# A change to a kernel

A Trainium2 kernel in raw Bass. Each change is traced through the code before it is run; then its result is given, and at the end why.

## The inputs

From the reference program:

~~~python
D_MODEL = 1024
BATCH = 1
SEQ = 512
DEPTH = 2
HEAD_DIM = 64
MLA_HEADS = 8
MLA_NOPE = 64
MLA_ROPE = 32
MLA_V = 64
MLA_Q_LORA = 384
MLA_KV_LORA = 256
ROPE_THETA = 10000.0
SWA_HEADS = 8
SWA_KV_HEADS = 2
SWA_WINDOW = 128
REL_BUCKETS = 32
REL_MAX_DIST = 128
FOX_HEADS = 16
D_FF = 4 * D_MODEL
D_PLE = 256
BLOCK_Q = 128
DN_ALPHA = (2 * DEPTH) ** 0.25
DN_BETA = (8 * DEPTH) ** -0.25
NORM_EPS = 1e-5
NEG_INF = -1e30
N_EVEN = (DEPTH + 1) // 2
N_ODD = DEPTH // 2
EVEN_SPLIT = (MLA_Q_LORA, MLA_KV_LORA, MLA_ROPE, SWA_HEADS * HEAD_DIM,
              SWA_KV_HEADS * HEAD_DIM, SWA_KV_HEADS * HEAD_DIM)
EVEN_IN = MLA_Q_LORA + MLA_KV_LORA + MLA_ROPE + (SWA_HEADS + 2 * SWA_KV_HEADS) * HEAD_DIM
EVEN_MIX = MLA_HEADS * MLA_V + SWA_HEADS * HEAD_DIM
ODD_SPLIT = (FOX_HEADS * HEAD_DIM, FOX_HEADS * HEAD_DIM, FOX_HEADS * HEAD_DIM, FOX_HEADS)
ODD_IN = 3 * FOX_HEADS * HEAD_DIM + FOX_HEADS
ODD_MIX = FOX_HEADS * HEAD_DIM
DEPTH_2 = 1
GLA_HEADS = 4
GLA_DK = 64
def setup_inputs(seed=0):
    out = dict(first_inputs(seed))
    for name, value in second_inputs(seed + 1).items():
        if name != "x":
            out[name + "_2"] = value
    return out
def setup_inputs(seed=0):
    import zlib
    import numpy as np
    out = dict(_drawn_inputs(seed))
    spreads = {}
    factors = {'ev_q_norm': 8.0,
     'ev_kv_norm': 8.0,
     'ev_sinks': 32.602,
     'ple_b_gate': 7.487,
     'b_gate_2': 8.0,
     'gla_norm_g_2': 7.882,
     'norm2_g_2': 4.797,
     'norm_f_g_2': 22.575,
     'rel_bias': 3.003}
    for name, (base, spread) in spreads.items():
        noise = np.random.default_rng([zlib.crc32(name.encode()), seed]).standard_normal(out[name].shape)
        drawn = base * np.exp(spread * noise) if base else spread * noise
        out[name] = __import__('jax').numpy.asarray(drawn.astype(out[name].dtype))
    for name, factor in factors.items():
        out[name] = (out[name] * factor).astype(out[name].dtype)
    return out
~~~

## The kernel

This version passes the check below. Parts that the changes do not touch are left out, as marked.

~~~python
from contextlib import ExitStack
import numpy as np
import concourse.bass as bass
from concourse import mybir
F32 = mybir.dt.float32
F32R = mybir.dt.float32r
ALU = mybir.AluOpType
ACT = mybir.ActivationFunctionType
P = 128
S = 512
T = S // P
D = 1024
KD = D // P
# ... lines 14 to 21 left out
HD = 64
MLA_H, SWA_H, FOX_H = 8, 8, 16
# ... lines 24 to 30 left out
GLA_H, DK, DV, GCH = 4, 64, 128, 64
NCH = S // GCH
RANK = 16
# ... lines 34 to 38 left out
FIRST, CHUNKS = {}, 0
for _name, _n in STAGES:
    FIRST[_name] = CHUNKS
    CHUNKS += _n
CAUSAL_AT = [0, 128, 384, 768]
WINDOW_AT = [0, 128, 384, 640]
CAUSAL_S = [(0, 0), (2, 0), (0, 128), (1, 0)]
WINDOW_S = [(0, 0), (0, 128), (1, 0), (1, 256)]
CAUSAL_ORDER = [(3, 1), (0, 3), (2, 3), (1, 4)]
WINDOW_ORDER = [(0, 2), (1, 2), (2, 4), (3, 4)]
CAUSAL_T = [0, 512, 1024, 896]
WINDOW_T = [0, 256, 512, 768]
# ... lines 51 to 53 left out
FOX0 = 16
def kind_of(h):
    return "mla" if h < MLA_H else "swa" if h < FOX0 else "fox"
def block_order(kind):
    return WINDOW_ORDER if kind == "swa" else CAUSAL_ORDER
def item_slot(h):
    return h % 2 if h < MLA_H else h // 2 % 2
def prob_slots(h):
    return 3 if h < FOX0 else 4
def staged_count(h):
    return 2 * h if h < MLA_H else 2 * (MLA_H + (h - MLA_H) // 2)
# ... lines 65 to 72 stand in the diff
    def __call__(self, instruction):
        self.n += 1
        instruction.then_inc(self.sem, 1)
        self.engine.wait_ge(self.sem, self.n + self.extra)
    def mark(self, instruction):
        self.n += 1
        instruction.then_inc(self.sem, 1)
    def settled(self):
        self.engine.wait_ge(self.sem, self.n + self.extra)
    def stand(self):
        self.n += 1
        self.engine.sem_inc(self.sem, 1)
# ... lines 85 to 95 left out
def program(nc, d, out):
    ctx = ExitStack()
    with ctx:
        def sb(name, shape, dt=F32, at=ctx):
            return at.enter_context(nc.sbuf_tensor(name, shape, dt))
        def sem(name):
            return ctx.enter_context(nc.semaphore(name))
        X = sb("X", [P, T, D])
        XTH = sb("XTH", [P, KD, S], F32R)
        XTL = sb("XTL", [P, KD, S], F32R)
# ... lines 106 to 108 left out
        IDENT = sb("IDENT", [P, P])
# ... lines 110 to 115 left out
        GAINS = sb("GAINS", [P, 7, KD])
        BIASES = sb("BIASES", [P, 4, KD])
        ONE = sb("ONE", [P, 1])
        MV = sb("MV", [P, T, 2])
        STD = sb("STD", [P, T])
        RSTD = sb("RSTD", [P, T])
        MN = sb("MN", [P, 4, T])
        SM = sb("SM", [P, 4, T])
        ES = sb("ES", [P, 4, T])
        NB = sb("NB", [P, 4, T])
        PS = ctx.enter_context(nc.psum_tensor("PS", [P, 8, S], F32))
        PSF = PS[:, :, :].rearrange("p b n -> p (b n)")
# ... lines 128 to 148 left out
        gates.close()
        attend = ExitStack()
        AQH = sb("AQH", [P, 2, S], F32R, at=attend)
# ... lines 152 to 161 stand in the diff
        KM = sb("KM", [P, MLA_H, S], at=first)
        VM = sb("VM", [P, T, 512], at=first)
        QS = sb("QS", [P, T, S], at=first)
        KS = sb("KS", [P, S], at=first)
        VS = sb("VS", [P, T, P], at=first)
        BIAS = sb("BIAS", [P, SWA_H, 2 * P], at=first)
        GAIN = sb("GAIN", [P, 5], at=first)
        SINK = sb("SINK", [P, SWA_H], at=first)
# ... lines 170 to 176 left out
        QF = sb("QF", [P, KD, S], at=second)
        KF = sb("KF", [P, KD, S], at=second)
        VF = sb("VF", [P, T, D], at=second)
# ... lines 180 to 182 left out
        CTOK = sb("CTOK", [P, T, RANK], at=second)
# ... lines 184 to 192 left out
        YN = HT[:, 16:24, :].rearrange("p (t k) n -> p t (k n)", t=T)
# ... lines 194 to 253 left out
        def probs(h):
            return (PB1 if h < FOX0 else PB2)[:, h % prob_slots(h), :]
# ... lines 256 to 258 left out
        chunk_used = sem("chunk_used")
# ... lines 260 to 282 left out
        staged = sem("staged")
        vstaged = sem("values_staged")
        scored = sem("scored")
        masked = sem("masked")
# ... lines 287 to 301 stand in the diff
        gates_z = sem("fgate_z")
        gates_log = sem("fgate_log")
# ... lines 304 to 346 left out
        pool_own = sem("pool_own")
        block = ctx.enter_context(nc.Block())
# ... lines 349 to 362 stand in the diff
                if j >= RAW:
                    sp.wait_ge(lo_split, j - RAW + 1 + RAW * i)
                sp.dma_start(RW[:, j % RAW, :], d["stream"][RAW * i + j]).then_inc(landed[j % RAW], 16)
            for j in range(RAW):
                if j >= 2:
# ... lines 368 to 381 stand in the diff
                sp.dma_start(out[:, t, :], X[:, t, :]).then_inc(out_stored, 16)
            sp.wait_ge(out_stored, 16 * T)
        @block.gpsimd
        def _(pool):
            own = Order(pool, pool_own)
            def cut(i, j):
                pool.wait_ge(landed[j % RAW], 16 * (j // RAW + 1) + 16 * i)
                if j >= WS:
                    pool.wait_ge(chunk_used, j - WS + 1 + RAW * i)
                pool.sem_inc(hi_split, 1)
                pool.tensor_scalar(WH[:, j % WS, :], RW[:, j % RAW, :], 1.0, 1.0,
                                   ALU.mult, ALU.mult).then_inc(hi_split, 1)
                pool.wait_ge(hi_split, 2 * (j + 1) + 2 * RAW * i)
                pool.tensor_tensor(WL[:, j % WS, :], RW[:, j % RAW, :], WH[:, j % WS, :].bitcast(F32),
                                   ALU.subtract).then_inc(lo_split, 1)
# ... lines 397 to 407 stand in the diff
                stage(AKH[0:96, s, :], AKL[0:96, s, :], KM[0:96, h, :], staged)
            def stage_pair(s, q, k):
# ... lines 410 to 416 stand in the diff
            over_chunks(pool, RAW, FIRST["out0"] + WS - 1, cut)
            pool.wait_ge(plain_out, 4)
# ... lines 419 to 422 left out
            stage_values(0, VM[:, :, 0:P])
            for h in range(16):
                if h % 2 == 0 and h >= 6 and h < 14:
                    pool.wait_ge(scored, 4 * (h + 1) if h == 6 else 4 * h)
                    stage_pair(h // 2 % 2 ^ 1, QS[:, (h - 6) // 2, :], KS[:, :])
                elif h < 6:
                    pool.wait_ge(scored, 4 * (h + 1))
                    stage_mla(h + 2)
                if h % 2 == 0 and h >= 2:
                    if h >= 4:
                        pool.wait_ge(o_ready, h - 2)
                    p = h // 2
                    stage_values(p % 2, VM[:, :, p * P:(p + 1) * P] if p < 4 else VS[:, :, :])
            over_chunks(pool, FIRST["out0"] + WS - 1, FIRST["out1"] + WS - 1, cut)
            pool.wait_ge(evac, E_FOX - 2)
# ... lines 438 to 473 stand in the diff
            def mm(o, a, b, start, stop):
                return pe.matmul(o, a, b, start=start, stop=stop)
            def mm3(o, ah, al, bh, bl, start, stop):
                mm(o, ah, bh, start, False)
                mm(o, ah, bl, False, False)
                return mm(o, al, bh, False, stop)
            def chunk(c, r=0, ready=True):
                if ready:
                    pe.wait_ge(lo_split, c + 1 + r)
            def features(c, bank, r=0, new=0, freed=None, steps=None):
                columns, k_tiles = (0, P, 2 * P, 3 * P), KD
                for k in range(k_tiles):
# ... lines 486 to 496 left out
                    if k % 2:
                        x.then_inc(chunk_used, 1)
# ... lines 499 to 518 left out
            def wide(c, r, h, l, first, order=(0, 1, 2, 3), late=None):
                chunk(c, r)
                for t in order:
                    if late and t == order[2]:
                        pe.wait_ge(*late)
                    x = wide_tile(t, c, h, l, first, False)
                x.then_inc(chunk_used, 1)
            def wide_tile(t, c, h, l, first, last):
                ts = slice(t * P, (t + 1) * P)
                for n in range(2):
                    w = slice(UNIT * n, UNIT * (n + 1))
                    x = mm3(PS[:, 2 * t + n, :], h[:, ts], l[:, ts],
                            WH[:, c % WS, w], WL[:, c % WS, w], first, last)
                return x
            def wide_end(c, a, b, parts_ready=None):
                chunk(c)
                for t in (0, 1):
                    wide_tile(t, c, *a, False, False)
                if parts_ready:
                    pe.wait_ge(hs_ready, parts_ready)
                for t in range(T):
                    if t >= 2:
                        wide_tile(t, c, *a, False, False)
                    if t == 0:
                        h, l = b
                        pe.wait_ge(hi_split, 2 * (c + 2))
                        for n in range(2):
                            w = slice(UNIT * n, UNIT * (n + 1))
                            mm(PS[:, n, :], h[:, 0:P], WH[:, (c + 1) % WS, w], False, False)
                            mm(PS[:, n, :], l[:, 0:P], WH[:, (c + 1) % WS, w], False, False)
                        chunk(c + 1)
                        for n in range(2):
                            w = slice(UNIT * n, UNIT * (n + 1))
                            x = mm(PS[:, n, :], h[:, 0:P], WL[:, (c + 1) % WS, w], False, True)
# ... lines 553 to 571 stand in the diff
                    k0 = max(0, i - 1) * P if kind == "swa" else 0
                    n = (i + 1) * P - k0
                    bank, col = (WINDOW_S if kind == "swa" else CAUSAL_S)[i]
                    q = slice(i * P, (i + 1) * P)
                    o = PS[:, bank, col:col + n]
                    x = mm3(o, AQH[rows, s, q], AQL[rows, s, q], AKH[rows, s, k0:k0 + n],
                            AKL[rows, s, k0:k0 + n], True, kind != "fox")
# ... lines 579 to 591 stand in the diff
                    for kb in range(k0, i + 1):
                        o = 3 * S + to[kb] + P * (i - kb)
# ... lines 594 to 627 stand in the diff
                    if kind and t < T - 1:
                        pe.wait_ge(centred, 3 * n + t + 1)
                    elif kind:
# ... lines 631 to 633 left out
                    src = YN[:, t, :] if kind == "rms" else X[:, t, :]
# ... lines 635 to 753 left out
            for n in range(6):
# ... lines 755 to 764 left out
                if n % 2:
                    x.then_inc(chunk_used, 1)
            pe.wait_ge(evac, 4)
            pe.wait_ge(plain_out, 1)
            chunk(FIRST["kn"])
            for k in range(2):
                for m in range(4):
                    w = slice(UNIT * k + P * m, UNIT * k + P * (m + 1))
                    x = mm3(PS[:, m, :], WH[:, FIRST["kn"] % WS, w], WL[:, FIRST["kn"] % WS, w],
                            CTH[:, 3 + k, :], CTL[:, 3 + k, :], k == 0, k == 1)
            x.then_inc(chunk_used, 1)
            pe.wait_ge(evac, 5)
# ... lines 777 to 788 stand in the diff
            block_end(0, "out0", "up0", "down0", 8, 0, 32, 0)
            boundary(1)
            embedding(FIRST["ple0"], 0, 3)
            boundary(2)
            chunk0 = FIRST["fox"]
# ... lines 794 to 824 left out
            pe.wait_ge(evac, 9)
            tokens(chunk0 + 16, 0)
# ... lines 827 to 841 stand in the diff
            boundary(5)
            c = FIRST["gla"]
            features(c, 0, new=7)
            def low_rank(_):
                pe.wait_ge(evac, 13)
                pe.wait_ge(gla_prep, 1)
                for k in range(KD):
                    x = mm3(PS[:, 2, :], TWH[:, k, :], TWL[:, k, :], XTH[:, k, :], XTL[:, k, :],
# ... lines 850 to 868 left out
            def score(t):
# ... lines 870 to 872 left out
                for h in range(GLA_H):
                    rows, p = slice(DK * (h % 2), DK * (h % 2 + 1)), h // 2
# ... lines 875 to 879 left out
            def key_values(t):
# ... lines 881 to 883 left out
                for e in range(2):
                    rows = slice(GCH * e, GCH * (e + 1))
# ... lines 886 to 927 left out
        def _(ve):
            own = Order(ve, ve_own)
            M, A, SUB, MAX, MIN = ALU.mult, ALU.add, ALU.subtract, ALU.max, ALU.min
            def spread(ap, n, at=1):
                shape = list(ap.shape)
                return ap.unsqueeze(at).to_broadcast(shape[:at] + [n] + shape[at:])
# ... lines 934 to 977 left out
            ve.wait_ge(chunk_used, FIRST["uq"])
            ve.tensor_scalar(QS[:, 2:4, :], PS[:, 0:2, :], -HD ** -0.5, None, M)
            ve.tensor_scalar(QS[:, 0:2, :], PS[:, 6:8, :], -HD ** -0.5, None, M).then_inc(evac, 1)
            for f in range(5):
                ve.wait_ge(lat_hi, f + 1)
                ve.scalar_tensor_tensor(CTL[:, f, :], PS[:, 2 + f, :], GAIN[:, f:f + 1],
                                        CTH[:, f, :].bitcast(F32), M, SUB).then_inc(lat_lo, 1)
            for half in range(2):
                ve.wait_ge(chunk_used, FIRST["uq"] + 2 + half)
# ... lines 987 to 993 left out
                own(ve.tensor_tensor(QM[HD:96, hs, :], QM[HD:96, hs, :], ROT[HD:96, :, :], A))
            ve.wait_ge(chunk_used, FIRST["out0"])
            ve.wait_ge(plain_out, 3)
            for n, (hi, lo, src) in enumerate(((AQH, AQL, QM), (AKH, AKL, KM))):
                if n:
                    ve.wait_ge(plain_out, 4)
                own(ve.tensor_copy(hi[0:96, 0, :], src[0:96, 0, :]))
# ... lines 1001 to 1021 stand in the diff
                    bank, col = (WINDOW_S if kind == "swa" else CAUSAL_S)[i]
                    init = 3e38
                    if kind == "mla":
                        other = MASKROW[:, S - n:S]
                    elif kind == "swa":
                        g = swa_head(h)
# ... lines 1028 to 1087 stand in the diff
                layer = kind == "layer"
                def residual(t):
                    if add:
                        if t < T - 1:
                            ve.wait_ge(tile_done, 3 * added[0] + t + 1)
                        else:
                            ve.wait_ge(chunk_used, end)
                        a = ALPHA if layer else 1.0
                        if layer:
                            own(ve.scalar_tensor_tensor(X[:, t, :], X[:, t, :], a, PSF[:, D * t:D * (t + 1)],
                                                        M, A, accum_out=MV[:, t, 0:1]))
                            ve.tensor_scalar(MV[:, t, 0:1], MV[:, t, 0:1], -1.0 / D, None,
                                             M).then_inc(var_ready, 1)
                        else:
                            ve.scalar_tensor_tensor(X[:, t, :], X[:, t, :], a, PSF[:, D * t:D * (t + 1)],
                                                    M, A).then_inc(var_ready, 1)
                def scale(t):
# ... lines 1105 to 1107 left out
                def normed_tile(t):
                    x, scale_t, done = X[:, t, :], RSTD[:, t:t + 1], last_centred if t == T - 1 else centred
                    if layer:
                        ve.tensor_scalar(x, x, MV[:, t, 0:1], scale_t, A, M).then_inc(done, 1)
# ... lines 1112 to 1231 left out
            def pad_parts(hi, lo, src, done):
# ... lines 1233 to 1235 left out
                ve.tensor_tensor(lo[:, :, 0:RANK], src[:, :, :], hi[:, :, 0:RANK].bitcast(F32), SUB).then_inc(done, 1)
# ... lines 1237 to 1239 left out
            ve.wait_ge(chunk_used, c + 4)
            ve.tensor_scalar(QF[:, 0:4, :], PS[:, 0:4, :], -HD ** -0.5, None, M).then_inc(evac, 1)
# ... lines 1242 to 1249 left out
            ve.scalar_tensor_tensor(LF[:, :], LZ[:, :], 0.0, LA[:, :], MIN, SUB).then_inc(gates_log, 1)
            ve.wait_ge(chunk_used, c + 8)
            ve.tensor_scalar(QF[:, 4:8, :], PS[:, 4:8, :], -HD ** -0.5, None, M).then_inc(evac, 1)
            ve.wait_ge(gates_sum, 1)
            ve.tensor_copy(CC_ROWS[:, :], PS[0:RANK, 4, :]).then_inc(gates_rows, 1)
            ve.tensor_copy(CTOK[:, :, :].rearrange("p t h -> p (t h)"), PS[:, 5, 0:T * RANK]).then_inc(gates_rows, 1)
            ve.wait_ge(chunk_used, c + 12)
            ve.tensor_copy(KF[:, 0:4, :], PS[:, 0:4, :]).then_inc(evac, 1)
            ve.wait_ge(chunk_used, c + 16)
            ve.tensor_copy(KF[:, 4:8, :], PS[:, 4:8, :]).then_inc(evac, 1)
# ... lines 1260 to 1283 stand in the diff
            boundary(4, FIRST["ple1"])
            embedding(FIRST["ple1"], 1)
# ... lines 1286 to 1295 left out
            ve.wait_ge(chunk_used, c + 4)
# ... lines 1297 to 1306 left out
            ve.wait_ge(chunk_used, c + 8)
# ... lines 1308 to 1348 left out
            def states(t):
                ve.wait_ge(gla_kv, t + 1)
                for e in range(2):
# ... lines 1352 to 1358 left out
                    for p in range(2):
                        for j in range(2):
                            rows, w = slice(DK * j, DK * (j + 1)), slice(DV * j, DV * (j + 1))
# ... lines 1362 to 1422 left out
        def _(act):
            own = Order(act, act_own)
            F = ACT
# ... lines 1426 to 1440 left out
            for j in range(4):
                w = slice(2 * j, 2 * j + 2)
                act.wait_ge(xs_landed[j], 16)
                act.copy(XTH[:, w, :], XS[:, w, :]).then_inc(xt_hi, 1)
# ... lines 1445 to 1451 left out
            act.activation(CSTD[:, :], CMV[:, :, 1], F.Sqrt, bias=EPS[:, 0:1]).then_inc(lat_std, 1)
            for f in range(5):
                act.wait_ge(lat_turned, f + 1)
                act.activation(CTH[:, f, :], PS[:, 2 + f, :], F.Copy, scale=GAIN[:, f:f + 1]).then_inc(lat_hi, 1)
            for half in range(2):
                b = slice(4 * half, 4 * half + 4)
                act.wait_ge(chunk_used, FIRST["uq"] + 2 + half)
                act.activation(QM[0:HD, b, :], PS[0:HD, b, :], F.Copy, scale=-MLA_SCALE).then_inc(plain_out, 1)
# ... lines 1460 to 1471 stand in the diff
                    p = probs(h)[:, at[i]:at[i + 1]]
                    act.activation(p, p, F.Exp, bias=bias[:, s, i:i + 1], scale=-1.0,
                                   accum_out=SM[:, s, i:i + 1]).then_inc(expd, 1)
# ... lines 1475 to 1512 stand in the diff
                if BOUND[b][1] == "layer":
                    load(G[:, 1, :], d["bias_vecs"][n:n + 1, :].to_broadcast([P, D]), vec_landed)
            def boundary(b):
# ... lines 1516 to 1526 left out
                def copy_out(t, ks=slice(0, KD)):
                    act.wait_ge(x_turned, 4 * b + t + 1)
                    src = PSF[:, D * t:D * (t + 1)].rearrange("p (k n) -> p k n", k=KD)
                    act.copy(YT[:, ks, t * P:(t + 1) * P], src[:, ks, :]).then_inc(yt_copied, 1)
# ... lines 1531 to 1535 left out
                if b < 7:
                    copy_out(T - 2)
                    copy_out(T - 1, slice(0, KD // 2))
                    if kind:
                        act.wait_ge(yt_copied, 5 * b + 4)
                        for k in range(1, KD):
# ... lines 1542 to 1545 left out
                            if layer:
                                x = act.activation(y, y, F.Identity, bias=BIASES[:, n, k:k + 1],
                                                   scale=GAINS[:, n, k:k + 1])
# ... lines 1549 to 1553 left out
            def embedding_inputs(layer, tiles_split):
                act.wait_ge(hs_ready, tiles_split)
                load(ER[:, :, :], d["pt"][layer], gate_landed)
                load(BG[:, :], d["gate_bias"][layer:layer + 1, :].to_broadcast([P, D]), gate_landed)
            def embedding(layer):
                for half in range(2):
# ... lines 1560 to 1566 stand in the diff
            vectors(1)
            embedding_inputs(0, 32)
# ... lines 1569 to 1573 left out
            load(BF[:, :], d["b_forget"].to_broadcast([P, RANK]), fox_landed)
            load(STEPS[:, :], d["steps"], fox_landed)
            act.wait_ge(gates_z, 3)
            own(act.activation(LA[:, :], LA[:, :], F.Exp, scale=-1.0))
# ... lines 1578 to 1594 stand in the diff
            vectors(4)
            embedding_inputs(1, 64)
# ... lines 1597 to 1606 left out
            act.activation(GA[:, :, :], GA[:, :, :], F.Ln, bias=1.0).then_inc(gla_act, 1)
            act.wait_ge(chunk_used, FIRST["gla"] + 12)
            for t in range(T):
                act.activation(GG[:, t, :], PS[:, t, :], F.Silu).then_inc(mix_out, 1)
            act.wait_ge(gla_prep, 5)
            ends = BT[:, :, :].rearrange("p f (n c) -> p f n c", c=GCH)[:, :, :, GCH - 1]
            act.activation(QI[:, :, :], BT[:, :, :], F.Exp).then_inc(gla_act, 1)
            act.activation(DEC[:, :, :], ends, F.Exp)
            act.activation(KI[:, :, :], BT[:, :, :], F.Exp, scale=-1.0).then_inc(gla_act, 1)
            act.activation(KK[:, :, :], KK[:, :, :], F.Exp).then_inc(gla_act, 1)
            def copy_banks(o, chunks):
                act.wait_ge(chunk_used, chunks)
# ... lines 1619 to 1661 left out
def stream_of(i):
# ... lines 1663 to 1665 left out
    pairs = lambda v, ax: np.take(v, [j for p in range(4) for j in (p, p + 4)], axis=ax)
# ... lines 1667 to 1716 left out
def kernel(**inputs):
# ... lines 1718 to 1725 left out
    arrays["xt"] = tiled(i["x"][0].T)
# ... lines 1727 to 1746 left out
    rows = nc.dram_tensor("bias_rows", (P, SWA_H, 3 * P), F32, kind="Internal").ap()
# ... lines 1748 to 1751 left out
    d["gate_rows"] = nc.dram_tensor("gate_rows", (RANK, S), F32, kind="Internal").ap()
# ... lines 1753 to 1756 left out
~~~

## The check

Each version is built for the chip and then run in the instruction-level simulator with its race detector on. The run must end, and the outputs must be finite and agree with the reference within bounds. A version can fail by a data race, a semaphore race, a deadlock, NaN or inf, wrong values, a read of memory that it has not written, or a refusal by the build. The simulator fills memory that was never written with NaN and refuses most reads of bytes that still belong to an earlier tile. The race detector takes semaphore waits and drains, with what follows from them, as order. Queue order serves between TensorE's matmuls and transposes, except in the row-tile case below; on another engine it does not order a compute instruction's write after an earlier compute instruction's read, whatever the distance. It also counts as data races, when nothing orders them, two engines on one PSUM bank and 32-partition quadrant, reads included; two matmuls from different row tiles of one tiling mode into one bank and quadrant; and two Pool instructions in which different Q7 cores both read or both write the same 16 partitions, the cores being counted from each operand's start partition. A wait on an engine's compute instruction covers its earlier compute instructions. Most reads of SBUF or PSUM bytes last written under another tensor's name are refused, padding included.

## Change 1, to the kernel above

~~~diff
--- before.py
+++ after.py
@@ -65,8 +65,6 @@
 def swa_head(h):
     j = (h - MLA_H) // 2
     return j + 4 * (h % 2)
-def out_tile(h):
-    return h // 2 if h < FOX0 else (h - FOX0) // 2
 class Order:
     def __init__(self, engine, sem):
         self.engine, self.sem, self.n, self.extra = engine, sem, 0, 0
@@ -152,10 +150,11 @@
         AQL = sb("AQL", [P, 2, S], F32R, at=attend)
         AKH = sb("AKH", [P, 2, S], F32R, at=attend)
         AKL = sb("AKL", [P, 2, S], F32R, at=attend)
-        AVH = sb("AVH", [P, 2, T, P], F32R, at=attend)
-        AVL = sb("AVL", [P, 2, T, P], F32R, at=attend)
+        AV = sb("AV", [P, 2, T, 2, 2 * HD], F32R, at=attend)
         PTH = sb("PTH", [P, 2, 1280], F32R, at=attend)
         PTL = sb("PTL", [P, 2, 1280], F32R, at=attend)
+        OB = sb("OB", [P, T, HD], at=attend)
+        ON = sb("ON", [P, T, P], at=attend)
         first = ExitStack()
         PB1 = sb("PB1", [P, 3, 1280], at=first)
         QM = sb("QM", [P, MLA_H, S], at=first)
@@ -287,15 +286,15 @@
         sunk = sem("sinks_exp")
         biased = sem("exp_biases")
         expd = sem("exponentials")
-        summed = sem("exp_sums")
-        normed = sem("normalised")
-        last_normed = sem("last_normalised")
         turned = sem("probs_turned")
         pt_hi = sem("probs_hi")
         pt_lo = sem("probs_lo")
         o_ready = sem("head_out")
-        o_hi = sem("head_out_hi")
-        o_lo = sem("head_out_lo")
+        o_part = sem("head_out_part")
+        o_normed = sem("head_out_normalised")
+        o_turned = sem("pair_out_turned")
+        o_hi = sem("pair_out_hi")
+        o_lo = sem("pair_out_lo")
         bc_landed = [sem(f"bc_landed{j}") for j in range(2)]
         gates_logit = sem("fgate_logits")
         gates_ln = sem("fgate_ln")
@@ -349,14 +348,6 @@
         BOUND = [(True, "layer", 0), (True, "layer", 1), (False, None, None), (True, "layer", 2),
                  (True, "layer", 3), (False, "rms", 4), (True, "rms", 5), (True, "rms", 6)]
         Y_BASE = [0, 4, 8, 12, 16, 20, 20, 20]
-        def fox_heads(engine, body):
-            for h in (FOX0, FOX0 + 1):
-                body(h, 0)
-            with engine.Fori(0, 3) as r:
-                for h in range(FOX0 + 2, FOX0 + 6):
-                    body(h, r)
-            for h in (FOX0 + 14, FOX0 + 15):
-                body(h, 0)
         @block.sync
         def _(sp):
             def load(i, j):
@@ -368,14 +359,15 @@
                     sp.wait_ge(xs_landed[j - 2], 16)
                 load(0, j)
             over_chunks(sp, RAW, FIRST["out1"] + RAW, load)
-            def load_row(h, r):
+            def load_row(h):
                 if h == FOX0:
                     sp.wait_ge(rows_stored, 16)
                 if h >= FOX0 + 2:
-                    sp.wait_ge(masked, 4 * (h - 1) + 16 * r)
-                src = d["gate_rows"][bass.ds(h - FOX0 + 4 * r, 1), :].to_broadcast([P, S])
+                    sp.wait_ge(masked, 4 * (h - 1))
+                src = d["gate_rows"][h - FOX0:h - FOX0 + 1, :].to_broadcast([P, S])
                 sp.dma_start(BC[:, h % 2, :], src).then_inc(bc_landed[h % 2], 16)
-            fox_heads(sp, load_row)
+            for h in range(FOX0, FOX0 + FOX_H):
+                load_row(h)
             over_chunks(sp, FIRST["out1"] + RAW, CHUNKS, load)
             for t in range(T):
                 sp.wait_ge(y_ready, Y_BASE[7] + t + 1)
@@ -397,11 +389,6 @@
             def stage(hi, lo, src, done):
                 own(pool.tensor_scalar(hi, src, 1.0, 1.0, ALU.mult, ALU.mult))
                 pool.tensor_tensor(lo, src, hi.bitcast(F32), ALU.subtract).then_inc(done, 1)
-            def stage_looped(hi, lo, src, done):
-                own.stand()
-                own(pool.tensor_tensor(hi, src, ONE[:, 0:1].to_broadcast([P, S]), ALU.mult))
-                own.stand()
-                pool.tensor_tensor(lo, src, hi.bitcast(F32), ALU.subtract).then_inc(done, 1)
             def stage_mla(h):
                 s = h % 2
                 stage(AQH[0:96, s, :], AQL[0:96, s, :], QM[0:96, h, :], staged)
@@ -410,7 +397,7 @@
                 stage(AQH[:, s, :], AQL[:, s, :], q, staged)
                 stage(AKH[:, s, :], AKL[:, s, :], k, staged)
             def stage_values(s, v):
-                stage(AVH[:, s, :, :], AVL[:, s, :, :], v, vstaged)
+                stage(AV[:, s, :, :, 0:HD], AV[:, s, :, :, HD:], v.rearrange("p t (e n) -> p t e n", e=2), vstaged)
             own(pool.memset(ONE[:, :], 1.0))
             for j in range(RAW):
                 cut(0, j)
@@ -438,36 +425,15 @@
             stage_pair(0, QF[:, 0, :], KF[:, 0, :])
             pool.wait_ge(evac, E_FOX)
             stage_values(0, VF[:, :, 0:P])
-            def fox_stage(h, r):
-                if h % 2 == 0 and h < FOX0 + 14:
-                    n = (h + 2 - FOX0) // 2
-                    if h > FOX0:
-                        pool.wait_ge(scored, 4 * h + 16 * r)
-                    s = n % 2
-                    stage_looped(AQH[:, s, :], AQL[:, s, :], QF[:, n + 2 * r, :], staged)
-                    stage_looped(AKH[:, s, :], AKL[:, s, :], KF[:, n + 2 * r, :], staged)
-                if h % 2 == 0 and h > FOX0:
-                    pool.wait_ge(o_ready, h - 2 + 4 * r)
-                    n = (h - FOX0) // 2
-                    s, v = n % 2, VF[:, :, bass.ds(n * P + 2 * P * r, P)]
-                    own.stand()
-                    own(pool.tensor_tensor(AVH[:, s, :, :], v,
-                                           ONE[:, 0:1].unsqueeze(1).to_broadcast([P, T, P]), ALU.mult))
-                    own.stand()
-                    pool.tensor_tensor(AVL[:, s, :, :], v, AVH[:, s, :, :].bitcast(F32),
-                                       ALU.subtract).then_inc(vstaged, 1)
-            for h in (FOX0, FOX0 + 1):
-                fox_stage(h, 0)
-            n1 = own.n
-            with pool.Fori(0, 3) as r:
-                own.extra = 18 * r
-                for h in range(FOX0 + 2, FOX0 + 6):
-                    fox_stage(h, r)
-            own.extra = 0
-            assert own.n == n1 + 18
-            own.n += 36
-            for h in (FOX0 + 14, FOX0 + 15):
-                fox_stage(h, 0)
+            for h in range(FOX0, FOX0 + FOX_H, 2):
+                n = (h - FOX0) // 2
+                if n < 7:
+                    if n:
+                        pool.wait_ge(scored, 4 * h)
+                    stage_pair((n + 1) % 2, QF[:, n + 1, :], KF[:, n + 1, :])
+                if n:
+                    pool.wait_ge(o_ready, h - 2)
+                    stage_values(n % 2, VF[:, :, n * P:(n + 1) * P])
             over_chunks(pool, FIRST["out1"] + WS - 1, CHUNKS, cut)
         @block.tensor
         def _(pe):
@@ -553,19 +519,32 @@
                     else:
                         x = wide_tile(t, c + 1, *b, False, True)
                     x.then_inc(*((tile_done, 1) if t < T - 1 else (chunk_used, 2)))
-            def outward(c, heads):
-                for k in range(KD - 2):
-                    wide(c + k, 0, XTH[:, k, :], XTL[:, k, :], k == 0,
-                         late=(o_lo, heads) if k == 0 else None)
-                wide_end(c + KD - 2, *((XTH[:, k, :], XTL[:, k, :]) for k in (KD - 2, KD - 1)))
-            def qk(h, r):
+            def outward(c, pairs):
+                xt = [(XTH[:, k, :], XTL[:, k, :]) for k in range(KD)]
+                pe.wait_ge(o_lo, pairs - 7)
+                chunk(c)
+                wide_tile(0, c, *xt[0], True, False)
+                turn_out(pairs - 1)
+                wide_tile(2, c, *xt[0], True, False)
+                pe.wait_ge(o_lo, pairs - 6)
+                chunk(c + 1)
+                wide_tile(0, c + 1, *xt[1], False, False)
+                pe.wait_ge(o_lo, pairs)
+                wide_tile(1, c, *xt[0], True, False)
+                wide_tile(3, c, *xt[0], True, False).then_inc(chunk_used, 1)
+                for t in (2, 1):
+                    wide_tile(t, c + 1, *xt[1], False, False)
+                wide_tile(3, c + 1, *xt[1], False, False).then_inc(chunk_used, 1)
+                for k in range(2, KD - 2):
+                    wide(c + k, 0, *xt[k], False)
+                wide_end(c + KD - 2, xt[KD - 2], xt[KD - 1])
+            def qk(h):
                 kind, s = kind_of(h), item_slot(h)
                 if h:
-                    pe.wait_ge(staged, staged_count(h) + (4 * r if h >= FOX0 else 0))
+                    pe.wait_ge(staged, staged_count(h))
+                    pe.wait_ge(masked, 4 * h)
                 else:
                     pe.wait_ge(first_staged, 2)
-                if h:
-                    pe.wait_ge(masked, 4 * h + 16 * r)
                 a = 0 if kind == "mla" else HD * (h % 2)
                 rows = slice(a, a + (96 if kind == "mla" else HD))
                 for i, _ in block_order(kind):
@@ -579,13 +558,11 @@
                     if kind == "fox":
                         x = mm(PS[:, bank, col + n - P:col + n], IDENT_R[:, :], TRI_R[:, :], False, True)
                     x.then_inc(scored, 1)
-            def turn(h, r):
+            def turn(h):
                 window = kind_of(h) == "swa"
-                pe.wait_ge(normed, h + 1 + 4 * r)
-                if not window:
-                    pe.wait_ge(last_normed, (h + 1 if h < MLA_H else h + 1 - SWA_H) + 4 * r)
+                pe.wait_ge(expd, 4 * (h + 1))
                 if h:
-                    pe.wait_ge(pt_lo, h + 4 * r)
+                    pe.wait_ge(pt_lo, h)
                 at, to = (WINDOW_AT, WINDOW_T) if window else (CAUSAL_AT, CAUSAL_T)
                 for i in range(T):
                     k0 = max(0, i - 1) if window else 0
@@ -594,34 +571,46 @@
                         p = at[i] + P * (kb - k0)
                         x = pe.transpose(PSF[:, o:o + P], probs(h)[:, p:p + P], IDENT[:, :])
                 x.then_inc(turned, 1)
-            def pv(h, r):
+            def pv(h):
                 window = kind_of(h) == "swa"
-                s, v, bank = h % 2, h // 2 % 2, 6 + h % 2
-                pe.wait_ge(pt_lo, h + 1 + 4 * r)
-                pe.wait_ge(vstaged, h // 2 + 1 + 2 * r)
+                e, v, bank = h % 2, h // 2 % 2, 6 + h % 2
+                to = WINDOW_T if window else CAUSAL_T
+                pe.wait_ge(pt_lo, h + 1)
+                pe.wait_ge(vstaged, h // 2 + 1)
                 if h >= 2:
-                    pe.wait_ge(o_lo, h - 1 + 4 * r)
-                if window:
-                    for kb in (0, 2, 1, 3):
-                        n = min(2, T - kb) * P
-                        p = slice(WINDOW_T[kb], WINDOW_T[kb] + n)
-                        x = mm3(PS[:, bank, kb * P:kb * P + n], AVH[:, v, kb, :], AVL[:, v, kb, :],
-                                PTH[:, s, p], PTL[:, s, p], kb == 0, kb == 3)
-                else:
-                    for kb in range(T):
-                        n = S - kb * P
-                        p = slice(CAUSAL_T[kb], CAUSAL_T[kb] + n)
-                        x = mm3(PS[:, bank, kb * P:S], AVH[:, v, kb, :], AVL[:, v, kb, :],
-                                PTH[:, s, p], PTL[:, s, p], kb == 0, kb == 3)
+                    pe.wait_ge(o_normed, h - 1)
+                for i in range(T):
+                    k0 = max(0, i - 1) if window else 0
+                    for kb in range(k0, i + 1):
+                        p = slice(to[kb] + P * (i - kb), to[kb] + P * (i - kb + 1))
+                        mm(PS[:, bank, i * P:(i + 1) * P], PTH[:, e, p], AV[:, v, kb, e, :], kb == k0, False)
+                    for kb in range(k0, i + 1):
+                        p = slice(to[kb] + P * (i - kb), to[kb] + P * (i - kb + 1))
+                        x = mm(PS[:, bank, i * P:i * P + HD], PTL[:, e, p], AV[:, v, kb, e, 0:HD], False, kb == i)
                 x.then_inc(o_ready, 1)
-            def attend_step(h, r, last):
-                if h + 2 <= last:
-                    qk(h + 2, r)
-                turn(h, r)
-                if h not in (0, FOX0):
-                    pv(h - 1, r)
-                if h == last:
-                    pv(h, r)
+            def turn_out(p):
+                pe.wait_ge(o_normed, 2 * p + 2)
+                if p:
+                    pe.wait_ge(o_lo, p)
+                for i in range(T):
+                    if p % 8 == 7:
+                        o = PS[:, 2, i * P:(i + 1) * P]
+                    else:
+                        o = PS[:, 2 + 3 * (i // 2), P * (2 + i % 2):P * (3 + i % 2)]
+                    x = pe.transpose(o, ON[:, i, :], IDENT[:, :])
+                x.then_inc(o_turned, 1)
+            def attend(h0):
+                qk(h0)
+                qk(h0 + 1)
+                for s in range(17):
+                    if s < 16:
+                        turn(h0 + s)
+                    if s + 2 < 16:
+                        qk(h0 + s + 2)
+                    if s % 2 and s >= 3:
+                        turn_out((h0 + s - 3) // 2)
+                    if s:
+                        pv(h0 + s - 1)
             def boundary(b):
                 add, kind, n = BOUND[b]
                 for t in range(T):
@@ -777,12 +766,9 @@
             pe.wait_ge(plain_out, 2)
             tokens(FIRST["vm"], 4, CTH[:, 3:5, :], CTL[:, 3:5, :], 2)
             pe.wait_ge(plain_out, 4)
-            qk(0, 0)
-            qk(1, 0)
-            for h in range(16):
-                attend_step(h, 0, 15)
+            attend(0)
             def block_end(b, name_out, name_up, name_down, groups, g0, k_tiles, k0):
-                outward(FIRST[name_out], 16 if b == 0 else 32)
+                outward(FIRST[name_out], 8 if b == 0 else 16)
                 boundary(b)
                 hidden(FIRST[name_up], groups, g0, b + 2)
                 down(FIRST[name_down], k_tiles, groups, g0, k0)
@@ -827,15 +813,7 @@
             pe.wait_ge(evac, 10)
             tokens(chunk0 + 20, 4)
             pe.wait_ge(evac, E_FOX - 1)
-            qk(FOX0, 0)
-            qk(FOX0 + 1, 0)
-            for h in (FOX0, FOX0 + 1):
-                attend_step(h, 0, FOX0 + 15)
-            with pe.Fori(0, 3) as r:
-                for h in range(FOX0 + 2, FOX0 + 6):
-                    attend_step(h, r, FOX0 + 15)
-            for h in (FOX0 + 14, FOX0 + 15):
-                attend_step(h, 0, FOX0 + 15)
+            attend(FOX0)
             block_end(3, "out1", "up1", "down1", 8, 8, 32, 32)
             boundary(4)
             embedding(FIRST["ple1"], 1, 6)
@@ -1001,21 +979,12 @@
                 ve.tensor_tensor(lo[0:96, 0, :], src[0:96, 0, :], hi[0:96, 0, :].bitcast(F32),
                                  SUB).then_inc(first_staged, 1)
             ve.tensor_copy(VM[:, :, :], PS[:, 4:8, :]).then_inc(evac, 1)
-            def sums(h, r):
-                kind, s = kind_of(h), h % prob_slots(h)
-                ve.wait_ge(expd, 4 * (h + 1) + 16 * r)
-                if kind == "swa":
-                    ve.wait_ge(sunk, h - 7)
-                    own(ve.tensor_tensor(SM[:, s, :], SM[:, s, :], ES[:, s, :], A))
-                ve.reciprocal(SM[:, s, :], SM[:, s, :]).then_inc(summed, 1)
-            def mask(h, r):
-                kind, s = kind_of(h), h % prob_slots(h)
-                if h >= FOX0 + 4:
-                    ve.wait_ge(turned, h - 3 + 4 * r)
-                elif h >= 3:
-                    ve.wait_ge(turned, min(h - 2, FOX0))
+            def mask(h):
+                kind, s = kind_of(h), h % 4
+                if h >= 3:
+                    ve.wait_ge(turned, h - 3 if h >= FOX0 + 4 else min(h - 2, FOX0))
                 if kind == "fox":
-                    ve.wait_ge(bc_landed[h % 2], 16 * ((h - FOX0) // 2 + 1) + 32 * r)
+                    ve.wait_ge(bc_landed[h % 2], 16 * ((h - FOX0) // 2 + 1))
                 for i, in_bank in block_order(kind):
                     n = min(i + 1, 2) * P if kind == "swa" else (i + 1) * P
                     at = (WINDOW_AT if kind == "swa" else CAUSAL_AT)[i]
@@ -1028,60 +997,62 @@
                         other, init = BIAS[:, g, 2 * P - n:2 * P], NSINK[:, g:g + 1]
                     else:
                         other = BC[:, h % 2, 0:n]
-                    ve.wait_ge(scored, 4 * h + in_bank + 16 * r)
-                    if kind == "fox":
-                        own.stand()
+                    ve.wait_ge(scored, 4 * h + in_bank)
                     x = ve.tensor_tensor_reduce(out=probs(h)[:, at:at + n], in0=PS[:, bank, col:col + n],
                                                 in1=other, scale=1.0, scalar=init, op0=A, op1=MIN,
                                                 accum_out=MN[:, s, i:i + 1])
                     x.then_inc(masked, 1)
-            def exp_bias(h, r):
-                if h >= FOX0:
-                    s = h % prob_slots(h)
-                    ve.wait_ge(masked, 4 * (h + 1) + 16 * r)
-                    cq = CTOK[:, :, bass.ds(h - FOX0 + 4 * r, 1)]
-                    nb, mn = (v[:, s, :].unsqueeze(2) for v in (NB, MN))
-                    own(ve.tensor_tensor(nb, mn, cq, SUB))
-                    ve.tensor_tensor(nb, nb, cq, A).then_inc(biased, 1)
-            def normalise(h, r):
-                kind, s = kind_of(h), h % prob_slots(h)
-                ve.wait_ge(summed, h + 1 + 4 * r)
-                at = (WINDOW_AT + [896]) if kind == "swa" else (CAUSAL_AT + [1280])
-                for i in range(T if kind == "swa" else T - 1):
-                    p = probs(h)[:, at[i]:at[i + 1]]
-                    x = ve.tensor_scalar(p, p, SM[:, s, i:i + 1], None, M)
-                x.then_inc(normed, 1)
-            def probs_lo(h, r):
+            def exp_bias(h):
+                s = h % 4
+                ve.wait_ge(masked, 4 * (h + 1))
+                cq = CTOK[:, :, h - FOX0:h - FOX0 + 1]
+                nb, mn = (v[:, s, :].unsqueeze(2) for v in (NB, MN))
+                own(ve.tensor_tensor(nb, mn, cq, SUB))
+                ve.tensor_tensor(nb, nb, cq, A).then_inc(biased, 1)
+            def probs_lo(h):
                 n = 896 if kind_of(h) == "swa" else 1280
-                ve.wait_ge(pt_hi, h + 1 + 4 * r)
+                ve.wait_ge(pt_hi, h + 1)
                 ve.tensor_tensor(PTL[:, h % 2, 0:n], PSF[:, 3 * S:3 * S + n],
                                  PTH[:, h % 2, 0:n].bitcast(F32), SUB).then_inc(pt_lo, 1)
-            def out_lo(h, r):
-                rows, tile = slice(HD * (h % 2), HD * (h % 2 + 1)), out_tile(h)
-                ve.wait_ge(o_hi, h + 1 + 4 * r)
-                ve.tensor_tensor(XTL[rows, tile + 2 * r, :], PS[rows, 6 + h % 2, :],
-                                 XTH[rows, tile + 2 * r, :].bitcast(F32), SUB).then_inc(o_lo, 1)
-            def attend_step(h, r, last):
-                if h + 2 <= last:
-                    mask(h + 2, r)
-                if h not in (0, 1, FOX0, FOX0 + 1):
-                    out_lo(h - 2, r)
-                if h < last:
-                    sums(h + 1, r)
-                if h + 2 <= last:
-                    exp_bias(h + 2, r)
-                probs_lo(h, r)
-                if h < last:
-                    normalise(h + 1, r)
-                if h == last:
-                    out_lo(h - 1, r)
-                    out_lo(h, r)
-            mask(0, 0)
-            mask(1, 0)
-            sums(0, 0)
-            normalise(0, 0)
-            for h in range(16):
-                attend_step(h, 0, 15)
+            def out_normed(h):
+                e, s = h % 2, h % 4
+                ve.wait_ge(expd, 4 * (h + 1))
+                if kind_of(h) == "swa":
+                    ve.wait_ge(sunk, h - 7)
+                    own(ve.tensor_tensor(SM[:, s, :], SM[:, s, :], ES[:, s, :], A))
+                own.mark(ve.reciprocal(SM[:, s, :], SM[:, s, :]))
+                ve.wait_ge(o_part, h + 1)
+                o = PS[:, 6 + e, :].rearrange("p (t n) -> p t n", t=T)[:, :, 0:HD]
+                own(ve.tensor_tensor(OB[:, :, :], o, OB[:, :, :], A))
+                ve.tensor_tensor(ON[:, :, HD * e:HD * (e + 1)], OB[:, :, :], spread(SM[:, s, :], HD, 2),
+                                 M).then_inc(o_normed, 1)
+            def out_lo(p):
+                ve.wait_ge(o_hi, p + 1)
+                to = XTL[:, p % 8, :]
+                hi = XTH[:, p % 8, :].bitcast(F32)
+                if p % 8 == 7:
+                    ve.tensor_tensor(to, PS[:, 2, :], hi, SUB).then_inc(o_lo, 1)
+                else:
+                    halves = PS[:, 2:6:3, 2 * P:]
+                    ve.tensor_tensor(to.rearrange("p (j n) -> p j n", j=2), halves,
+                                     hi.rearrange("p (j n) -> p j n", j=2), SUB).then_inc(o_lo, 1)
+            def attend(h0):
+                for h in (h0, h0 + 1):
+                    mask(h)
+                    if h0:
+                        exp_bias(h)
+                for s in range(19):
+                    if 2 <= s < 18:
+                        out_normed(h0 + s - 2)
+                    if s + 2 < 16:
+                        mask(h0 + s + 2)
+                        if h0:
+                            exp_bias(h0 + s + 2)
+                    if s < 16:
+                        probs_lo(h0 + s)
+                    if s % 2 == 0 and s >= 4:
+                        out_lo((h0 + s - 4) // 2)
+            attend(0)
             added = [0]
             def boundary(b, end):
                 add, kind, n = BOUND[b]
@@ -1260,24 +1231,7 @@
             for n in range(2):
                 ve.wait_ge(chunk_used, c + 20 + 4 * n)
                 ve.tensor_copy(VF[:, :, UNIT * n:UNIT * (n + 1)], PS[:, 4 * n:4 * n + 4, :]).then_inc(evac, 1)
-            mask(FOX0, 0)
-            mask(FOX0 + 1, 0)
-            exp_bias(FOX0, 0)
-            exp_bias(FOX0 + 1, 0)
-            sums(FOX0, 0)
-            normalise(FOX0, 0)
-            for h in (FOX0, FOX0 + 1):
-                attend_step(h, 0, FOX0 + 15)
-            n = own.n
-            with ve.Fori(0, 3) as r:
-                own.extra = 20 * r
-                for h in range(FOX0 + 2, FOX0 + 6):
-                    attend_step(h, r, FOX0 + 15)
-            own.extra = 0
-            assert own.n - n == 20
-            own.n += 40
-            for h in (FOX0 + 14, FOX0 + 15):
-                attend_step(h, 0, FOX0 + 15)
+            attend(FOX0)
             boundary(3, FIRST["up1"])
             hidden(FIRST["up1"], 8)
             split_hidden(FIRST["down1"], 32)
@@ -1460,12 +1414,12 @@
             act.wait_ge(chunk_used, FIRST["vm"])
             for e in range(2):
                 act.copy(KM[0:HD, e::2, :], PS[HD * e:HD * (e + 1), 0:4, :]).then_inc(plain_out, 1)
-            def exps(h, r):
-                kind, s = kind_of(h), h % prob_slots(h)
+            def exps(h):
+                kind, s = kind_of(h), h % 4
                 at = (WINDOW_AT + [896]) if kind == "swa" else (CAUSAL_AT + [1280])
                 bias = NB if kind == "fox" else MN
                 if kind == "fox":
-                    act.wait_ge(biased, h + 1 - FOX0 + 4 * r)
+                    act.wait_ge(biased, h + 1 - FOX0)
                 for done, (i, _) in enumerate(block_order(kind)):
                     if kind != "fox":
                         act.wait_ge(masked, 4 * h + done + 1)
@@ -1475,38 +1429,38 @@
                 if kind == "swa":
                     g = swa_head(h)
                     act.activation(ES[:, s, :], MN[:, s, :], F.Exp, bias=SINK[:, g:g + 1]).then_inc(sunk, 1)
-            def normalise_last(h, r):
-                if kind_of(h) != "swa":
-                    act.wait_ge(summed, h + 1 + 4 * r)
-                    p = probs(h)[:, CAUSAL_AT[T - 1]:1280]
-                    act.activation(p, p, F.Copy,
-                                   scale=SM[:, h % prob_slots(h), T - 1:T]).then_inc(last_normed, 1)
-            def probs_hi(h, r):
+            def probs_hi(h):
                 n = 896 if kind_of(h) == "swa" else 1280
-                act.wait_ge(turned, h + 1 + 4 * r)
+                act.wait_ge(turned, h + 1)
                 if h >= 2:
-                    act.wait_ge(o_ready, h - 1 + 4 * r)
+                    act.wait_ge(o_ready, h - 1)
                 act.copy(PTH[:, h % 2, 0:n], PSF[:, 3 * S:3 * S + n]).then_inc(pt_hi, 1)
-            def out_hi(h, r):
-                rows, tile = slice(HD * (h % 2), HD * (h % 2 + 1)), out_tile(h)
-                act.wait_ge(o_ready, h + 1 + 4 * r)
-                act.copy(XTH[rows, tile + 2 * r, :], PS[rows, 6 + h % 2, :]).then_inc(o_hi, 1)
-            def attend_step(h, r, last):
-                if h not in (0, 1, FOX0, FOX0 + 1):
-                    out_hi(h - 2, r)
-                probs_hi(h, r)
-                if h + 2 <= last:
-                    exps(h + 2, r)
-                if h < last:
-                    normalise_last(h + 1, r)
-                if h == last:
-                    out_hi(h - 1, r)
-                    out_hi(h, r)
-            exps(0, 0)
-            exps(1, 0)
-            normalise_last(0, 0)
-            for h in range(16):
-                attend_step(h, 0, 15)
+            def out_part(h):
+                act.wait_ge(o_ready, h + 1)
+                if h:
+                    act.wait_ge(o_normed, h)
+                o = PS[:, 6 + h % 2, :].rearrange("p (t n) -> p t n", t=T)[:, :, HD:]
+                act.copy(OB[:, :, :], o).then_inc(o_part, 1)
+            def out_hi(p):
+                act.wait_ge(o_turned, p + 1)
+                if p % 8 == 7:
+                    act.copy(XTH[:, p % 8, :], PS[:, 2, :]).then_inc(o_hi, 1)
+                else:
+                    act.copy(XTH[:, p % 8, :].rearrange("p (j n) -> p j n", j=2),
+                             PS[:, 2:6:3, 2 * P:]).then_inc(o_hi, 1)
+            def attend(h0):
+                exps(h0)
+                exps(h0 + 1)
+                for s in range(18):
+                    if s >= 2:
+                        out_part(h0 + s - 2)
+                    if s < 16:
+                        probs_hi(h0 + s)
+                    if s + 2 < 16:
+                        exps(h0 + s + 2)
+                    if s % 2 and s >= 3:
+                        out_hi((h0 + s - 3) // 2)
+            attend(0)
             def vectors(b):
                 n = BOUND[b][2]
                 load(G[:, 0, :], d["gain_rows"][n:n + 1, :].to_broadcast([P, D]), vec_landed)
@@ -1560,7 +1514,7 @@
                     for t in range(T):
                         act.wait_ge(emb_z, 8 * layer + 4 * half + t + 1)
                         act.activation(SG[:, t, :], SG[:, t, :], F.Sigmoid).then_inc(emb_sig, 1)
-            act.wait_ge(o_lo, 16)
+            act.wait_ge(o_lo, 8)
             vectors(0)
             boundary(0)
             act.wait_ge(y_ready, 4)
@@ -1578,17 +1532,8 @@
             act.activation(LA[:, :], LA[:, :], F.Ln, bias=1.0).then_inc(gates_ln, 1)
             act.wait_ge(gates_rows, 1)
             act.dma_start(d["gate_rows"], CC_ROWS[:, :]).then_inc(rows_stored, 16)
-            exps(FOX0, 0)
-            exps(FOX0 + 1, 0)
-            normalise_last(FOX0, 0)
-            for h in (FOX0, FOX0 + 1):
-                attend_step(h, 0, FOX0 + 15)
-            with act.Fori(0, 3) as r:
-                for h in range(FOX0 + 2, FOX0 + 6):
-                    attend_step(h, r, FOX0 + 15)
-            for h in (FOX0 + 14, FOX0 + 15):
-                attend_step(h, 0, FOX0 + 15)
-            act.wait_ge(o_lo, 32)
+            attend(FOX0)
+            act.wait_ge(o_lo, 16)
             vectors(3)
             boundary(3)
             act.wait_ge(y_ready, 16)
~~~

### Trace

1. Hunks in order.
- `out_tile` is removed.
- `AVH`/`AVL` become one `AV` `[P, 2, T, 2, 2*HD]`; `OB` and `ON` are new.
- `summed`, `normed` and `last_normed` go; `o_part`, `o_normed` and `o_turned` come.
- `fox_heads`, the Fori loops and `stage_looped` go. SP `load_row`, Pool staging and the fox heads are unrolled.
- `outward` now counts pairs and calls `turn_out(pairs - 1)`.
- PE `turn` waits on `expd`. `pv` puts queries on partitions in banks 6/7. `turn_out` transposes `ON` into banks 2 and 5, or bank 2 alone for p % 8 == 7.
- VE gets `out_normed` and a pair-wise `out_lo`. SM, MN, ES and NB use slot h % 4.
- ACT gets `out_part` and a pair-wise `out_hi`. Final waits become `o_lo` 8 and 16.

2. Space. `AVH`+`AVL` were 2·4096 = 8192 B per partition, and `AV` is 2·4·2·128·4 = 8192 B. `OB` adds 1024 B and `ON` 2048 B. The total cannot be formed from the printed lines, and 3 KiB is small.

3. Does `AV` hold what `pv` reads? `stage(AV[:, s, :, :, 0:HD], AV[:, s, :, :, HD:], v.rearrange(...))` puts hi in columns 0:64 and lo in 64:128 for each e. `pv` multiplies `PTH[:, e, p]` by all 128 columns, giving hi·hi | hi·lo, then `PTL` by 0:HD only. The sum of the two halves is the three-product result. `vstaged` still counts one per pair, against the wait `h // 2 + 1`.

4. Accumulation in bank 6/7. For i=0..3 each group opens with `kb == k0`, which clears written-bits of the whole bank but keeps data, as the Trainium skill's PSUM page states. Group i ends before group i+1 starts, so no open partial sum loses its bit. Window i=2 has kb 1,2 with k0=1: PTH starts at kb=1 and PTL stops at kb=2. The columns `to[kb] + P*(i-kb)` for causal i=3 are 384, 768, 1152 and 896, matching what `turn` wrote. Sound.

5. `OB` reuse. `out_part(h)` waits `o_normed, h`, so the reader of head h-1 is finished. `out_normed(h)` waits `o_part, h + 1`, and its `own` covers both the marked reciprocal and the add. Both engines read bank 6+e one after the other. `pv(h)` waits `o_normed, h - 1`, covering head h-2 in the same bank. Closed.

6. `ON` is single. Could `out_normed(2)` overwrite it while `turn_out(0)` reads it? At PE step s=3 `turn_out(0)` comes before `pv(2)`. `out_normed(2)` needs `o_part` 3, which needs `o_ready` 3, incremented by `pv(2)`. A wait on that matmul covers the earlier transposes.

7. Slots h % 4. ACT `exps(h)` overwrites SM and ES of head h-4 after `masked` of head h. VE issues `mask(h)` in step h-2, behind `out_normed(h-4)`. MN: `mask(h)` waits `turned` h-2, thus `expd` of head h-3, which lies behind the ES read of head h-4. For fox, `turned` h-3 reaches `expd` of head h-4, the last reader of NB. These hold.

8. Deadlock at s=3: PE runs `turn(3)`, `qk(5)`, `turn_out(0)`, `pv(2)`. `turn_out(0)` needs `o_normed` 2, from `out_normed(1)` at VE step 3. That needs `out_part(1)` at ACT step 3, from `pv(1)` at PE step 2. Every link points backwards. At the end, `turn_out(7)` needs `o_normed` 16, from `pv(15)` at s=16, and `o_lo` 7, from VE step 16. No cycle appears.

9. Banks of `turn_out`. For p=0: `o = PS[:, 2 + 3 * (i // 2), P * (2 + i % 2):P * (3 + i % 2)]` writes bank 2 columns 256:512 for i=0,1 and bank 5 columns 256:512 for i=2,3. Causal `turn(h)` fills `PSF[:, 1536:2816]`, that is banks 3, 4 and bank 5 columns 0:256. Causal scores of i=1 sit in bank 2 columns 0:256. The bytes are disjoint, but the banks are shared on all four quadrants. The PSUM page says disjoint columns in one bank still collide, reads included.

10. Is bank 5 free of readers when `turn_out(0)` starts? PE has just issued `turn(3)`, whose `turned` 4 lets ACT run `act.copy(PTH[:, 1, 0:1280], PSF[:, 1536:2816])`, reading bank 5. `turn_out(0)` waits only `o_normed` 2; `if p:` skips `o_lo`. `o_normed` 2 comes from VE `out_normed(1)`, which waits `o_part` 2 from ACT `out_part(1)`. ACT issues that before `probs_hi(3)` in the same step, so it does not cover the copy. VE's latest `probs_lo` ahead of `out_normed(1)` is that of head 2. The wait that would cover head 3, `pt_lo` 4, stands in `pv(3)` and `turn(4)`, both later on PE.

11. Could `qk(5)` close it? It waits `staged` 10 and `masked` 20. `masked` 20 is `mask(4)`, which waits `turned` 2. `staged` 10 follows `scored` 16. Neither reaches `probs_hi(3)`. The PE write and ACT read of bank 5 are therefore unordered, as is VE `probs_lo(3)` on that bank.

12. Bank 2 as well: VE `mask(5)` reads i=1 at `PS[:, 2, 0:256]` after `scored` 24. VE issues it after `out_normed(1)`, so `o_normed` 2 does not cover it. `turn_out(0)` follows `qk(5)` directly on PE. A PE write and VE read of bank 2 with no order.

13. After it: `out_hi(0)` at ACT step 3 reads banks 2 and 5. `turn(4)` waits `expd` 20 and `pt_lo` 4. `exps(4)` came in step 2, and `probs_lo(3)` only needs `pt_hi` 4, issued before `out_hi(0)`. So `turn(4)` may write bank 5 during that read. The same pattern recurs for odd steps of the causal heads, fox included. Window heads need only 896 columns of `turn` and score banks 0 and 1, so they are spared.

14. `outward`: `turn_out(7)` uses bank 2 and waits `o_lo` 7; tiles 0 and 2 use banks 0,1 and 4,5. Tiles 1 and 3 (banks 2,3 and 6,7) wait `o_lo` 8. Nothing worse here.

15. Weighing: arithmetic, slots and progress hold. The failing place is the shared use of banks 2 and 5 by `turn_out` without `pt_lo` or `masked` of the current heads. The missing order exists at the first call, s=3, and an ordering-based detector should report it before outputs are compared. The forecast is a PSUM bank race between TensorE and ScalarE or VectorE.

Verdict before the run: it fails with a data race (chance of passing: 6 in 100).

### Result

The version failed with a data race.

~~~text
PsumBankConflict: PSUM bank conflict (core 0): Activation READ(PS) and the earlier PE WRITE(PS) both use PSUM bank 5, partitions 0-31, and nothing orders them: the earlier instruction is PE instruction #640 and engine Activation is only synchronized with PE instructions through #624.
Prior Instruction I-1347 :  PE Matmult out=[dt.float32@PS_set+2944:[[4096, 128], [1, 128]]] in=[dt.float32@IDENT_set:[[128, 128], [1, 128]], dt.float32@ON_set+384:[[512, 128], [1, 128]]] start_tensor_calc=True stop_tensor_calc=True is_transpose=True tile_size=(128, 128) tile_position=(0, 0)  update:S[pair_out_turned]++1
Current Instruction I-10463 : ACT TensorCopy wait:S[head_out]>=2 out=[dt.float32r@PTH_set+1280:[[2560, 128], [1, 1280]]] in=[dt.float32@PS_set+1536:[[4096, 128], [1, 1280]]]  update:S[probs_hi]++1
~~~

## Trying a fix

Step 10 found this: `PS_set+2944` is bank 5, column 384, the i=3 transpose of `turn_out(0)`; Activation's `PS_set+1536` read with `head_out>=2` is `probs_hi(3)`. Steps 12 and 13 give the sibling gaps. Bank 2 alone, guarded both ways by `masked` and `o_lo`, closes all.

~~~diff
--- before.py
+++ after.py
@@ -544,4 +544,6 @@
                     pe.wait_ge(staged, staged_count(h))
                     pe.wait_ge(masked, 4 * h)
+                    if h % 16 >= 6:
+                        pe.wait_ge(o_lo, h // 2 - 2)
                 else:
                     pe.wait_ge(first_staged, 2)
@@ -591,11 +593,9 @@
             def turn_out(p):
                 pe.wait_ge(o_normed, 2 * p + 2)
+                pe.wait_ge(masked, min(8 * p + 24, 64 * (p // 8 + 1)))
                 if p:
                     pe.wait_ge(o_lo, p)
                 for i in range(T):
-                    if p % 8 == 7:
-                        o = PS[:, 2, i * P:(i + 1) * P]
-                    else:
-                        o = PS[:, 2 + 3 * (i // 2), P * (2 + i % 2):P * (3 + i % 2)]
+                    o = PS[:, 2, i * P:(i + 1) * P]
                     x = pe.transpose(o, ON[:, i, :], IDENT[:, :])
                 x.then_inc(o_turned, 1)
@@ -1031,10 +1031,5 @@
                 to = XTL[:, p % 8, :]
                 hi = XTH[:, p % 8, :].bitcast(F32)
-                if p % 8 == 7:
-                    ve.tensor_tensor(to, PS[:, 2, :], hi, SUB).then_inc(o_lo, 1)
-                else:
-                    halves = PS[:, 2:6:3, 2 * P:]
-                    ve.tensor_tensor(to.rearrange("p (j n) -> p j n", j=2), halves,
-                                     hi.rearrange("p (j n) -> p j n", j=2), SUB).then_inc(o_lo, 1)
+                ve.tensor_tensor(to, PS[:, 2, :], hi, SUB).then_inc(o_lo, 1)
             def attend(h0):
                 for h in (h0, h0 + 1):
@@ -1042,5 +1037,5 @@
                     if h0:
                         exp_bias(h)
-                for s in range(19):
+                for s in range(18):
                     if 2 <= s < 18:
                         out_normed(h0 + s - 2)
@@ -1051,6 +1046,6 @@
                     if s < 16:
                         probs_lo(h0 + s)
-                    if s % 2 == 0 and s >= 4:
-                        out_lo((h0 + s - 4) // 2)
+                    if s % 2 and s >= 3:
+                        out_lo((h0 + s - 3) // 2)
             attend(0)
             added = [0]
@@ -1444,9 +1439,5 @@
             def out_hi(p):
                 act.wait_ge(o_turned, p + 1)
-                if p % 8 == 7:
-                    act.copy(XTH[:, p % 8, :], PS[:, 2, :]).then_inc(o_hi, 1)
-                else:
-                    act.copy(XTH[:, p % 8, :].rearrange("p (j n) -> p j n", j=2),
-                             PS[:, 2:6:3, 2 * P:]).then_inc(o_hi, 1)
+                act.copy(XTH[:, p % 8, :], PS[:, 2, :]).then_inc(o_hi, 1)
             def attend(h0):
                 exps(h0)
~~~

Bank 5 no longer holds pair outputs. `turn_out(p)` waits until every issued score is masked, and the next `qk` waits for `out_lo(p)`, which now ends the odd Vector step before the next `mask`, so no wait cycle forms: at s=3 all its sources are in step 3 or earlier. The counts cap at 64 and 128. The remaining risk is a second fault beyond the first pair, since the first run stopped early. Chance of passing: 82 in 100.

The patched version passed the check.

The run confirms that `turn_out` in bank 2 with the added waits passes; the patched version was not run on a chip. It cures the fault and keeps the change. It gives up some overlap: `turn_out` waits for the scores already issued, and the next `qk` waits for `out_lo`. For heads 8 to 15, whose scores use banks 0 and 1, that `o_lo` wait is more than the banks need. No run tested one wait alone.

## Why change 1 failed

The deciding rule, from the message and the Trainium skill's PSUM page, is by bank and quadrant, so disjoint columns do not help. Before the change TensorE wrote the head outputs to banks 6 and 7 alone, straight from `pv`, and `pe.wait_ge(o_lo, h - 1 + 4 * r)` guarded the reuse; no head output was transposed into banks 2 to 5, which hold scores or the transposed probabilities. By that page, an overlap on a chip raises `PSUM_COLLISION` and can return wrong data to the reader.

The trace in hindsight. The forecast of the trace was right. Step 10 decided it, and step 11 holds as well: `qk(5)` adds no order. The guard `if p:` is not what lost the order: for a later p, `o_lo` p comes from Vector step 2p + 2 and does not cover `probs_hi(2p + 3)` either. The faults of steps 12 and 13, `mask(5)` reading bank 2 and `turn(4)` writing under `out_hi(0)`, follow from the code but are not in the message. The patched version has neither: `turn_out` has left bank 5, and in bank 2 the `masked` wait stands before its write and the `o_lo` wait before the next scores. Moving `out_lo` to the end of the odd Vector step, ahead of the next `mask`, keeps that `o_lo` wait from closing a cycle. Step 2 left its total open.

To carry over. When a change puts a new TensorE output into the spare columns of a PSUM bank, list every other engine's access to that bank in the quadrants it writes, whatever the columns, and find for each an order before or after the write.
